# GpSimd sample-window copy pacing: a small scratch tile, its semaphore and an elementwise instruction at each pacing wait

A Trainium2 kernel in raw Bass, reviewed for correctness before it was run.

## The reference

~~~python
import math
import jax, jax.numpy as jnp
from jax import lax
import numpy as np
D_MODEL = 2048
BATCH = 1
SEQ = 256
DEPTH = 1
DEC_BATCH = 8
DEC_SEQ = 8
PAST_LEN = 2048
PAGE_SIZE = 128
HEAD_DIM = 128
H_FOX = 8
DIL_PAIRS = ((128, 1), (512, 4), (2048, 16))
N_GROUPS = 3
H_PER_GROUP = 4
H_DIL = N_GROUPS * H_PER_GROUP
N_BUCKETS = 32
MAX_DISTANCE = 2048
D_FF = -(-(8 * D_MODEL) // (3 * 256)) * 256
D_FOX = H_FOX * HEAD_DIM
D_DIL = H_DIL * HEAD_DIM
D_DIL_OUT = H_PER_GROUP * HEAD_DIM
IN_SPLITS = (D_FOX, 2 * D_FOX, 3 * D_FOX, 3 * D_FOX + H_FOX, 3 * D_FOX + H_FOX + D_DIL, 3 * D_FOX + H_FOX + 2 * D_DIL)
D_IN = 3 * D_FOX + H_FOX + 3 * D_DIL
Q_BLOCK = 128
ATTN_SCALE = HEAD_DIM ** -0.5
RMS_EPS = 1e-6
NEG_INF = -1e30
FORGET_BIAS_INIT = 7.0
kernel_name = 'fox_dilated_hybrid_step'
def rmsnorm(x, g):
    xf = x.astype(jnp.float32)
    y = xf * lax.rsqrt(jnp.mean(xf * xf, axis=-1, keepdims=True) + RMS_EPS)
    return (y * g.astype(jnp.float32)).astype(x.dtype)
def t5_bucket(dist):
    max_exact = N_BUCKETS // 2
    d_f = jnp.maximum(dist, 1).astype(jnp.float32)
    large = max_exact + (jnp.log(d_f / max_exact) / math.log(MAX_DISTANCE / max_exact) * (N_BUCKETS - max_exact)).astype(jnp.int32)
    return jnp.where(dist < max_exact, dist, jnp.minimum(large, N_BUCKETS - 1))
def swiglu(h, w_gate_up, w_down):
    gu = jnp.einsum('bsd,df->bsf', h, w_gate_up)
    g, u = jnp.split(gu, 2, axis=-1)
    return jnp.einsum('bsf,fd->bsd', jax.nn.silu(g) * u, w_down)
def project_in(h, w_in, b_forget):
    B, S, _ = h.shape
    proj = jnp.einsum('bsd,de->bse', h, w_in)
    q_f, k_f, v_f, f_logit, q_d, k_d, v_d = jnp.split(proj, IN_SPLITS, axis=-1)
    fox = lambda t: t.reshape(B, S, H_FOX, HEAD_DIM)
    dil = lambda t: t.reshape(B, S, N_GROUPS, H_PER_GROUP, HEAD_DIM)
    log_f = jax.nn.log_sigmoid((f_logit + b_forget).astype(jnp.float32))
    return fox(q_f), fox(k_f), fox(v_f), log_f, dil(q_d), dil(k_d), dil(v_d)
def fox_attend(q, k, v, bias_q, bias_k, q_pos, k_pos):
    s = jnp.einsum('bqhd,bshd->bhqs', q, k).astype(jnp.float32) * ATTN_SCALE
    s = s + jnp.transpose(bias_q, (0, 2, 1))[:, :, :, None] + jnp.transpose(bias_k, (0, 2, 1))[:, :, None, :]
    causal = k_pos[None, :] <= q_pos[:, None]
    s = jnp.where(causal[None, None], s, NEG_INF)
    p = jax.nn.softmax(s, axis=-1)
    return jnp.einsum('bhqs,bshd->bqhd', p.astype(v.dtype), v)
def fox_prompt(q, k, v, log_f):
    B, S = q.shape[:2]
    n_blk = S // Q_BLOCK
    c = jnp.cumsum(log_f, axis=1)
    k_pos = jnp.arange(S, dtype=jnp.int32)
    q_blocks = q.reshape(B, n_blk, Q_BLOCK, H_FOX, HEAD_DIM).swapaxes(0, 1)
    c_blocks = c.reshape(B, n_blk, Q_BLOCK, H_FOX).swapaxes(0, 1)
    starts = jnp.arange(n_blk, dtype=jnp.int32) * Q_BLOCK
    def body(args):
        q_blk, c_blk, start = args
        q_pos = start + jnp.arange(Q_BLOCK, dtype=jnp.int32)
        return fox_attend(q_blk, k, v, c_blk, -c, q_pos, k_pos)
    o = lax.map(body, (q_blocks, c_blocks, starts))
    return o.swapaxes(0, 1).reshape(B, S, H_FOX, HEAD_DIM)
def fox_sample(q, k_new, v_new, log_f_new, cache_k, cache_v, cache_logf, page_table):
    B, T = q.shape[:2]
    past_k = cache_k[page_table].reshape(B, -1, H_FOX, HEAD_DIM)
    past_v = cache_v[page_table].reshape(B, -1, H_FOX, HEAD_DIM)
    past_lf = cache_logf[page_table].reshape(B, -1, H_FOX).astype(jnp.float32)
    P = past_k.shape[1]
    k_all = jnp.concatenate([past_k, k_new.astype(past_k.dtype)], axis=1)
    v_all = jnp.concatenate([past_v, v_new.astype(past_v.dtype)], axis=1)
    g_new = jnp.cumsum(log_f_new, axis=1)
    past_suffix = jnp.flip(jnp.cumsum(jnp.flip(past_lf, axis=1), axis=1), axis=1) - past_lf
    bias_k = jnp.concatenate([past_suffix, -g_new], axis=1)
    q_pos = P + jnp.arange(T, dtype=jnp.int32)
    k_pos = jnp.arange(P + T, dtype=jnp.int32)
    return fox_attend(q, k_all, v_all, g_new, bias_k, q_pos, k_pos)
def dilated_group_attend(q, k_all, v_all, q_idx, window, dil, table_g):
    n_steps = window // dil + 1
    steps = jnp.arange(n_steps, dtype=jnp.int32)
    idx = q_idx[:, None] - steps[None, :] * dil
    valid = idx >= 0
    idx_c = jnp.maximum(idx, 0)
    kg = k_all[:, idx_c]
    vg = v_all[:, idx_c]
    rel = table_g[t5_bucket(steps * dil)]
    s = jnp.einsum('bqhd,bqnhd->bhqn', q, kg).astype(jnp.float32) * ATTN_SCALE
    s = s + rel.astype(jnp.float32).T[None, :, None, :]
    s = jnp.where(valid[None, None], s, NEG_INF)
    lse = jax.nn.logsumexp(s, axis=-1)
    p = jnp.exp(s - lse[..., None])
    o = jnp.einsum('bhqn,bqnhd->bqhd', p.astype(vg.dtype), vg)
    return o, jnp.transpose(lse, (0, 2, 1))
def combine_groups(outs, lses):
    w = jax.nn.softmax(jnp.stack(lses, axis=0), axis=0)
    o = jnp.stack(outs, axis=0)
    return jnp.einsum('gbqh,gbqhd->bqhd', w.astype(o.dtype), o)
def group_tables(rel_bias_table):
    return [rel_bias_table[:, g * H_PER_GROUP:(g + 1) * H_PER_GROUP] for g in range(N_GROUPS)]
def dilated_prompt(q_d, k_d, v_d, rel_bias_table):
    B, S = q_d.shape[:2]
    n_blk = S // Q_BLOCK
    tables = group_tables(rel_bias_table)
    k_groups = [k_d[:, :, g] for g in range(N_GROUPS)]
    v_groups = [v_d[:, :, g] for g in range(N_GROUPS)]
    q_blocks = q_d.reshape(B, n_blk, Q_BLOCK, N_GROUPS, H_PER_GROUP, HEAD_DIM).swapaxes(0, 1)
    starts = jnp.arange(n_blk, dtype=jnp.int32) * Q_BLOCK
    def body(args):
        q_blk, start = args
        q_idx = start + jnp.arange(Q_BLOCK, dtype=jnp.int32)
        outs, lses = [], []
        for g, (window, dil) in enumerate(DIL_PAIRS):
            o, l = dilated_group_attend(q_blk[:, :, g], k_groups[g], v_groups[g], q_idx, window, dil, tables[g])
            outs.append(o)
            lses.append(l)
        return combine_groups(outs, lses)
    o = lax.map(body, (q_blocks, starts))
    return o.swapaxes(0, 1).reshape(B, S, H_PER_GROUP, HEAD_DIM)
def dilated_sample(q_d, k_alls, v_alls, buf_lens, rel_bias_table):
    T = q_d.shape[1]
    tables = group_tables(rel_bias_table)
    outs, lses = [], []
    for g, (window, dil) in enumerate(DIL_PAIRS):
        q_idx = buf_lens[g] + jnp.arange(T, dtype=jnp.int32)
        o, l = dilated_group_attend(q_d[:, :, g], k_alls[g], v_alls[g], q_idx, window, dil, tables[g])
        outs.append(o)
        lses.append(l)
    return combine_groups(outs, lses)
def merge_out(h, o_fox, o_dil, w_gate, b_gate, w_o_fox, w_o_dil, w_out):
    B, S, _ = h.shape
    gates = jax.nn.sigmoid(jnp.einsum('bsd,de->bse', h, w_gate) + b_gate)
    g_fox, g_dil = jnp.split(gates, 2, axis=-1)
    y_fox = jnp.einsum('bse,ed->bsd', o_fox.reshape(B, S, D_FOX), w_o_fox)
    y_dil = jnp.einsum('bse,ed->bsd', o_dil.reshape(B, S, D_DIL_OUT), w_o_dil)
    return jnp.einsum('bse,ed->bsd', g_fox * y_fox + g_dil * y_dil, w_out)
def mixer_prompt(h, rel_bias_table, w_in, b_forget, w_gate, b_gate, w_o_fox, w_o_dil, w_out):
    q_f, k_f, v_f, log_f, q_d, k_d, v_d = project_in(h, w_in, b_forget)
    o_fox = fox_prompt(q_f, k_f, v_f, log_f)
    o_dil = dilated_prompt(q_d, k_d, v_d, rel_bias_table)
    y = merge_out(h, o_fox, o_dil, w_gate, b_gate, w_o_fox, w_o_dil, w_out)
    S = h.shape[1]
    win_rows = []
    for g, (window, _) in enumerate(DIL_PAIRS):
        keep = min(window, S)
        win_rows.append(k_d[:, S - keep:, g])
        win_rows.append(v_d[:, S - keep:, g])
    return y, (k_f, v_f, log_f), win_rows
def mixer_sample(h, cache_k, cache_v, cache_logf, page_table, win_k, win_v, rel_bias_table,
                 w_in, b_forget, w_gate, b_gate, w_o_fox, w_o_dil, w_out):
    q_f, k_f, v_f, log_f, q_d, k_d, v_d = project_in(h, w_in, b_forget)
    o_fox = fox_sample(q_f, k_f, v_f, log_f, cache_k, cache_v, cache_logf, page_table)
    k_alls = [jnp.concatenate([win_k[g], k_d[:, :, g].astype(win_k[g].dtype)], axis=1) for g in range(N_GROUPS)]
    v_alls = [jnp.concatenate([win_v[g], v_d[:, :, g].astype(win_v[g].dtype)], axis=1) for g in range(N_GROUPS)]
    buf_lens = [win_k[g].shape[1] for g in range(N_GROUPS)]
    o_dil = dilated_sample(q_d, k_alls, v_alls, buf_lens, rel_bias_table)
    y = merge_out(h, o_fox, o_dil, w_gate, b_gate, w_o_fox, w_o_dil, w_out)
    win_rows = []
    for g in range(N_GROUPS):
        win_rows.append(k_alls[g][:, -buf_lens[g]:])
        win_rows.append(v_alls[g][:, -buf_lens[g]:])
    return y, (k_f, v_f, log_f), win_rows
def finish_layer(x, m, g_post_mix, g_pre_ffn, g_post_ffn, w_gate_up, w_down):
    x = x + rmsnorm(m, g_post_mix)
    return x + rmsnorm(swiglu(rmsnorm(x, g_pre_ffn), w_gate_up, w_down), g_post_ffn)
def stack_layers(rows, i):
    return jnp.stack([r[i] for r in rows], axis=0)
def setup_inputs(seed: int = 0) -> dict:
    key = jax.random.key(seed)
    ks = jax.random.split(key, 32)
    f32 = jnp.float32
    n_pages = PAST_LEN // PAGE_SIZE
    n_used = DEC_BATCH * n_pages
    n_phys = n_used + max(1, n_used // 4)
    def nrm(k, shape, scale):
        return jax.random.normal(k, shape, f32) * scale
    win_lens = [min(w, PAST_LEN) for (w, _) in DIL_PAIRS]
    page_table = jax.random.permutation(ks[5], n_phys)[:n_used].reshape(DEC_BATCH, n_pages).astype(jnp.int32)
    return {
        'x_prompt': nrm(ks[0], (BATCH, SEQ, D_MODEL), 1.0),
        'x_sample': nrm(ks[1], (DEC_BATCH, DEC_SEQ, D_MODEL), 1.0),
        'cache_fox_k': nrm(ks[2], (DEPTH, n_phys, PAGE_SIZE, H_FOX, HEAD_DIM), 1.0),
        'cache_fox_v': nrm(ks[3], (DEPTH, n_phys, PAGE_SIZE, H_FOX, HEAD_DIM), 1.0),
        'cache_fox_logf': jax.nn.log_sigmoid(FORGET_BIAS_INIT + nrm(ks[4], (DEPTH, n_phys, PAGE_SIZE, H_FOX), 1.0)),
        'page_table': page_table,
        'cache_win1_k': nrm(ks[6], (DEPTH, DEC_BATCH, win_lens[0], H_PER_GROUP, HEAD_DIM), 1.0),
        'cache_win1_v': nrm(ks[7], (DEPTH, DEC_BATCH, win_lens[0], H_PER_GROUP, HEAD_DIM), 1.0),
        'cache_win2_k': nrm(ks[8], (DEPTH, DEC_BATCH, win_lens[1], H_PER_GROUP, HEAD_DIM), 1.0),
        'cache_win2_v': nrm(ks[9], (DEPTH, DEC_BATCH, win_lens[1], H_PER_GROUP, HEAD_DIM), 1.0),
        'cache_win3_k': nrm(ks[10], (DEPTH, DEC_BATCH, win_lens[2], H_PER_GROUP, HEAD_DIM), 1.0),
        'cache_win3_v': nrm(ks[11], (DEPTH, DEC_BATCH, win_lens[2], H_PER_GROUP, HEAD_DIM), 1.0),
        'rel_bias_table': nrm(ks[12], (N_BUCKETS, H_DIL), 0.5),
        'norm_pre_mix': 1.0 + nrm(ks[13], (DEPTH, D_MODEL), 0.1),
        'norm_post_mix': 1.0 + nrm(ks[14], (DEPTH, D_MODEL), 0.1),
        'norm_pre_ffn': 1.0 + nrm(ks[15], (DEPTH, D_MODEL), 0.1),
        'norm_post_ffn': 1.0 + nrm(ks[16], (DEPTH, D_MODEL), 0.1),
        'w_in': nrm(ks[17], (DEPTH, D_MODEL, D_IN), D_MODEL ** -0.5),
        'b_forget': FORGET_BIAS_INIT + nrm(ks[18], (DEPTH, H_FOX), 0.5),
        'w_gate': nrm(ks[19], (DEPTH, D_MODEL, 2 * D_MODEL), D_MODEL ** -0.5),
        'b_gate': nrm(ks[20], (DEPTH, 2 * D_MODEL), 0.1),
        'w_o_fox': nrm(ks[21], (DEPTH, D_FOX, D_MODEL), D_FOX ** -0.5),
        'w_o_dil': nrm(ks[22], (DEPTH, D_DIL_OUT, D_MODEL), D_DIL_OUT ** -0.5),
        'w_out': nrm(ks[23], (DEPTH, D_MODEL, D_MODEL), D_MODEL ** -0.5),
        'w_gate_up': nrm(ks[24], (DEPTH, D_MODEL, 2 * D_FF), D_MODEL ** -0.5),
        'w_down': nrm(ks[25], (DEPTH, D_FF, D_MODEL), D_FF ** -0.5),
    }
def reference(x_prompt, x_sample, cache_fox_k, cache_fox_v, cache_fox_logf, page_table,
              cache_win1_k, cache_win1_v, cache_win2_k, cache_win2_v, cache_win3_k, cache_win3_v,
              rel_bias_table, norm_pre_mix, norm_post_mix, norm_pre_ffn, norm_post_ffn,
              w_in, b_forget, w_gate, b_gate, w_o_fox, w_o_dil, w_out, w_gate_up, w_down):
    xp, xs = x_prompt, x_sample
    fox_p_rows, fox_s_rows, win_p_rows, win_s_rows = [], [], [], []
    for l in range(DEPTH):
        mix_w = (w_in[l], b_forget[l], w_gate[l], b_gate[l], w_o_fox[l], w_o_dil[l], w_out[l])
        ffn_w = (norm_post_mix[l], norm_pre_ffn[l], norm_post_ffn[l], w_gate_up[l], w_down[l])
        m_p, fox_p, win_p = mixer_prompt(rmsnorm(xp, norm_pre_mix[l]), rel_bias_table, *mix_w)
        xp = finish_layer(xp, m_p, *ffn_w)
        m_s, fox_s, win_s = mixer_sample(
            rmsnorm(xs, norm_pre_mix[l]), cache_fox_k[l], cache_fox_v[l], cache_fox_logf[l], page_table,
            [cache_win1_k[l], cache_win2_k[l], cache_win3_k[l]],
            [cache_win1_v[l], cache_win2_v[l], cache_win3_v[l]],
            rel_bias_table, *mix_w)
        xs = finish_layer(xs, m_s, *ffn_w)
        fox_p_rows.append(fox_p)
        fox_s_rows.append(fox_s)
        win_p_rows.append(win_p)
        win_s_rows.append(win_s)
    return (xp, xs,
            stack_layers(fox_p_rows, 0), stack_layers(fox_p_rows, 1), stack_layers(fox_p_rows, 2),
            stack_layers(fox_s_rows, 0), stack_layers(fox_s_rows, 1), stack_layers(fox_s_rows, 2),
            stack_layers(win_p_rows, 0), stack_layers(win_p_rows, 1), stack_layers(win_p_rows, 2),
            stack_layers(win_p_rows, 3), stack_layers(win_p_rows, 4), stack_layers(win_p_rows, 5),
            stack_layers(win_s_rows, 0), stack_layers(win_s_rows, 1), stack_layers(win_s_rows, 2),
            stack_layers(win_s_rows, 3), stack_layers(win_s_rows, 4), stack_layers(win_s_rows, 5))
_drawn_inputs = setup_inputs
def setup_inputs(seed=0):
    import zlib
    import numpy as np
    out = dict(_drawn_inputs(seed))
    spreads = {}
    factors = {'cache_fox_logf': 6.176}
    for name, (base, spread) in spreads.items():
        noise = np.random.default_rng([zlib.crc32(name.encode()), seed]).standard_normal(out[name].shape)
        drawn = base * np.exp(spread * noise) if base else spread * noise
        out[name] = __import__('jax').numpy.asarray(drawn.astype(out[name].dtype))
    for name, factor in factors.items():
        out[name] = (out[name] * factor).astype(out[name].dtype)
    return out
~~~

## The kernel before

This version passed the check below.

Parts that the change does not touch are left out, as marked.

~~~python
from contextlib import ExitStack
import numpy as np
import concourse.bass as bass
from concourse import mybir
F32 = mybir.dt.float32
F32R = mybir.dt.float32r
U32 = mybir.dt.uint32
I32 = mybir.dt.int32
ALU = mybir.AluOpType
ACT = mybir.ActivationFunctionType
AX = mybir.AxisListType.X
P = 128
DM = 2048
KT = DM // P
SEQ, DB, DT = 256, 8, 8
NS = DB * DT
T = SEQ + NS
HD = 128
HF, HG, NG = 8, 4, 3
HDIL = HG * NG
NB = 32
DFF = 5632
FB = DFF // P
KQ = 11
PAST, PAGE = 2048, 128
NPG = PAST // PAGE
DIL = ((128, 1), (512, 4), (2048, 16))
SCALE = HD ** -0.5
EPS = 1e-6
NEG = -1e30
KO = HF + HG
NQ = HF + HDIL
KPG = NPG + 1 + 2 + 4
U_FQ, U_FK, U_FV = 0, 8, 16
U_DQ, U_DK, U_DV = 24, 36, 48
U_GATE = 60
U_O = U_GATE + 2 * KT
U_OUT = U_O + KT
U_UP = U_OUT + KT
U_DOWN = U_UP + 2 * FB
U_END = U_DOWN + 4 * KT
C_ID, C_REV, C_UP, C_LOW, C_CAUSAL, C_UPB, C_BLK, C_SEL, C_END = 0, 128, 256, 384, 512, 640, 704, 768, 864
# ... lines 43 to 79 left out
SPICK = NG * DT * (P + NS)
NPICK = SPICK + NG * 384
# ... lines 82 to 98 left out
def build(nc, I, O, scratch):
    with ExitStack() as ctx:
        sem_names = []
        def sem(name):
            sem_names.append(name)
            return ctx.enter_context(nc.semaphore(name))
# ... lines 105 to 119 left out
        cols = sb("cols", [P, 96], F32, C0 + 1024)
        stat = sb("stat", [P, 16], F32, C0 + 1408)
        M0 = C0 + 1536
        sT = sb("sT", [P, 2 * NQ, NS], F32, M0)
        sV = sb("sV", [NS, NQ, HD], F32, M0 + 10240)
        o_hi = sb("o_hi", [P, HF + HG, T], F32R, M0 + 20480)
        o_lo = sb("o_lo", [P, HF + HG, T], F32R, M0 + 35840)
        X0 = M0 + 51200
        pT = sb("pT", [P, 24, SEQ], F32, X0)
        pV = sb("pV", [P, 2, 12, HD], F32, X0 + 24576)
        Y0 = X0 + 24576 + 12288
        x_nat = sb("x_nat", [P, 3, DM], F32, X0)
        xT0 = sb("xT0", [P, KT, T], F32, X0 + 24576)
        picks = sb("picks", [NB + 1, NPICK], F32, M0 + 20480)
        tables = sb("tables", [NB + 1, HDIL], F32, M0)
        rvec = sb("rvec", [HG, NG, 384], F32, M0 + 64)
        colraw = sb("colraw", [96, P], F32, M0 + 4672)
        sq = sb("sq", [P, 2, T], F32, M0 + 5184)
        rstd = sb("rstd", [P, T], F32, M0 + 7744)
        ntmp = sb("ntmp", [P, 2, 4, T], F32, M0 + 9024)
        k_stage = sb("k_stage", [P, 2, 3, 256], F32, Y0)
        v_stage = sb("v_stage", [P, 2, T], F32, Y0 + 6144)
        lf = sb("lf", [P, 3, 8], F32, Y0 + 8704)
        lfw = sb("lfw", [P, 8, 24], F32, Y0 + 8800)
        wf = sb("wf", [P, KT, 8], F32, Y0 + 9568)
        wf_hi = sb("wf_hi", [P, KT, 8], F32R, Y0 + 10080)
        wf_lo = sb("wf_lo", [P, KT, 8], F32R, Y0 + 10592)
        bfb = sb("bfb", [P, 8], F32, Y0 + 11104)
        upper = sb("upper", [P, P], F32, Y0 + 11136)
        causal = sb("causal", [P, P], F32, Y0 + 11648)
        upb = sb("upb", [NS, NS], F32, Y0 + 12160)
        cTd = sb("cTd", [8, HF, SEQ], F32, X0 + 16384)
        cTs = sb("cTs", [8, SEQ], F32, Y0 + 5120)
        negones = sb("negones", [8, P], F32, Y0 + 6144)
        pr = sb("pr", [P, NG, 384], F32, Y0)
        f_pt = sb("f_pt", [P, 384], F32, Y0 + 1536)
        f_q = sb("f_q", [P, SEQ], F32, Y0 + 3072)
        f_v = sb("f_v", [P, 2, HD], F32, Y0 + 4096)
        d_pt = sb("d_pt", [P, 384], F32, Y0 + 4608)
        d_v = sb("d_v", [P, 2, HD], F32, Y0 + 6144)
        d_q = sb("d_q", [P, NG, SEQ], F32, Y0 + 7168)
        d_h = sb("d_h", [P, NG, SEQ], F32, Y0 + 10240)
        rev = sb("rev", [P, P], F32, Y0 + 13312 + 32)
        sbias = sb("sbias", [P, 96], F32, Y0 + 13856 + 0)
        nbias = sb("nbias", [NS, 96], F32, Y0 + 14240)
        gkeep = sb("gkeep", [NS, 8], F32, Y0 + 14624)
        Z = X0
        kraw = sb("kraw", [P, 3, 1024], F32, B0)
        vraw = sb("vraw", [P, 3, 1024], F32, B0 + 12288)
        kt_hi = sb("kt_hi", [P, 2, 1024], F32R, B0 + 24576)
        kt_lo = sb("kt_lo", [P, 2, 1024], F32R, B0 + 32768)
        v_hi = sb("v_hi", [P, 2, 1024], F32R, B0 + 40960)
        v_lo = sb("v_lo", [P, 2, 1024], F32R, B0 + 98304)
        fs = sb("fs", [64, PAST + NS], F32, B0 + 49152)
        pt = sb("pt", [P, NPG, P], F32R, B0 + 57600)
        pg = sb("pg", [P, 840], F32R, B0 + 65792)
        ds_ = sb("ds_", [32, NG * (P + NS)], F32, B0 + 69152)
        qf_hi = sb("qf_hi", [P, 576], F32R, B0 + 75552)
        qf_lo = sb("qf_lo", [P, 576], F32R, B0 + 77856)
        qd_hi = sb("qd_hi", [P, 1664], F32R, B0 + 80160)
        qd_lo = sb("qd_lo", [P, 1664], F32R, B0 + 86816)
        of = sb("of", [P, 1024], F32, B0 + 32768)
        od = sb("od", [64, 512], F32, B0 + 36864)
        pn = sb("pn", [NS, 160], F32, B0 + 97568)
        fm = sb("fm", [64, 16], F32, B0 + 98208)
        dm = sb("dm", [32, 4], F32, B0 + 98272)
        bx = sb("bx", [P, NPG, HF, DT], F32, B0 + 93472)
        sn_b = sb("sn_b", [NS, 160], F32, Y0 + 15040)
        sn = sb("sn", [NS, DB, NQ, DT], F32, Y0 + 4096)
        bk = sb("bk", [P, HF, DB, NPG], F32, Y0 + 9216)
        tab = sb("tab", [1, P], I32, Y0 + 13344)
        sel = sb("sel", [P, 96], F32, Y0 + 14656)
        blk = sb("blk", [NS, NS], F32, Z + 12832)
        lfp = sb("lfp", [P, 1024], F32, Z)
        lft = sb("lft", [P, HF, DB, NPG], F32, Z + 4096)
        lfs = sb("lfs", [P, HF, DB, NPG], F32, Z + 8192)
        low = sb("low", [P, P], F32, Z + 12288)
        tcol = sb("tcol", [P, 1], U32, Z + 12800)
        gates = sb("gates", [P, 2 * KT, T], F32, X0)
        mtmp = sb("mtmp", [P, 2, 2, T], F32, M0)
        outT = sb("outT", [P, KT, T], F32, X0)
        xT = sb("xT", [P, KT, T], F32, X0 + 20480)
        q_hi = sb("q_hi", [P, KQ, T], F32R, M0)
        q_lo = sb("q_lo", [P, KQ, T], F32R, M0 + 14080)
        a_hi = sb("a_hi", [P, KQ, T], F32R, B0)
        a_lo = sb("a_lo", [P, KQ, T], F32R, B0 + 20480)
        hid = sb("hid", [P, FB, T], F32, M0 + 34560)
        yacc = sb("yacc", [P, KT, T], F32, M0 + 28160)
        sig = sb("sig", [P, 2, T], F32, M0 + 90880)
        gs = sb("gs", [P, 2, T], F32, M0 + 90880 + 2560)
        x1T = sb("x1T", [P, KT, T], F32, M0 + 48640)
        y_nat = sb("y_nat", [P, 3, DM], F32, M0 + 69120)
        ps = ctx.enter_context(nc.psum_tensor("ps", [P, 8, 512], F32))
        in_x, in_cols, in_pick, in_lf = sem("in_x"), sem("in_cols"), sem("in_pick"), sem("in_lf")
        neg_row = sem("neg_row")
        cols_t, cols_ok = sem("cols_t"), sem("cols_ok")
        x_tr, x_evd, x_eva = sem("x_tr"), sem("x_evd"), sem("x_eva")
        bias_mm, bias_ev, rvec_st, hank_st = sem("bias_mm"), sem("bias_ev"), sem("rvec_st"), sem("hank_st")
        sq_ready, ss_mm, rms_d, rms_a = sem("sq_ready"), sem("ss_mm"), sem("rms_d"), sem("rms_a")
        nrm_ready, nrm_hi, nrm_done = sem("nrm_ready"), sem("nrm_hi"), sem("nrm_done")
        xT_spill = sem("xT_spill")
        wf_h, wf_l, f_mm, lf_z, lf_exp, lf_ok, out_lf = [sem(x) for x in (
            "wf_h", "wf_l", "f_mm", "lf_z", "lf_exp", "lf_ok", "out_lf")]
        raw_ld = [sem("raw_ld0"), sem("raw_ld1")]
        hi_done, lo_done = sem("hi_done"), sem("lo_done")
        unit_done = sem("unit_done")
        acc_free = sem("acc_free")
        nat_t, nat_ev = sem("nat_t"), sem("nat_ev")
        k_out = [sem("k_out0"), sem("k_out1")]
        v_out = sem("v_out")
        vchain = sem("vchain")
        pa_pre, pa_cum, pa_free, pa_q, pa_v = sem("pa_pre"), sem("pa_cum"), sem("pa_free"), sem("pa_q"), sem("pa_v")
        pa_s, pa_m, pa_e, pa_p, pa_t, pa_c, pa_o = [sem(f"pa_{x}") for x in "smeptco"]
        pd_c, pd_h, pd_free, pd_q, pd_v = sem("pd_c"), sem("pd_h"), sem("pd_free"), sem("pd_q"), sem("pd_v")
        pd_s, pd_m, pd_e, pd_p, pd_t, pd_pc, pd_o = [sem(f"pd_{x}") for x in ("s", "m", "e", "p", "t", "pc", "o")]
        tab_ld, lfp_ld, lft_t, lft_ok, lfs_ok, bk_mm, sn_mm, pre_ok = [sem(x) for x in (
            "tab_ld", "lfp_ld", "lft_t", "lft_ok", "lfs_ok", "bk_mm", "sn_mm", "pre_ok")]
        k_ld = [sem(f"k_ld{i}") for i in range(3)]
        v_ld = [sem(f"v_ld{i}") for i in range(3)]
        tr_a, tr_b = sem("tr_a"), sem("tr_b")
        kh_a, kh_b, kl_a, kl_b = sem("kh_a"), sem("kh_b"), sem("kl_a"), sem("kl_b")
        v_h, v_l = sem("v_h"), sem("v_l")
        bx_ok, qb_ok, sc_done, new_tr, s_out = sem("bx_ok"), sem("qb_ok"), sem("sc_done"), sem("new_tr"), sem("s_out")
        f_max, d_max, f_exp, d_exp, p_ok = sem("f_max"), sem("d_max"), sem("f_exp"), sem("d_exp"), sem("p_ok")
        p_tr, p_hi, p_lo = sem("p_tr"), sem("p_hi"), sem("p_lo")
        pv_done, o_done, of_ok, od_ok, o_tr, o_ev = [sem(x) for x in ("pv_done", "o_done", "of_ok", "od_ok", "o_tr", "o_ev")]
        g_sig = sem("g_sig")
        xT_ld, x1_st, sg_done, q_h, q_l, x1_ld = [sem(x) for x in ("xT_ld", "x1_st", "sg_done", "q_h", "q_l", "x1_ld")]
        y_tr, y_evd, y_eva, y_out, win_out = sem("y_tr"), sem("y_evd"), sem("y_eva"), sem("y_out"), sem("win_out")
        w_in, w_gate, w_out = I["w_in"][0], I["w_gate"][0], I["w_out"][0]
        w_up, w_down = I["w_gate_up"][0], I["w_down"][0]
        def kblocks(w):
            return w.rearrange("(k p) n -> p k n", p=P)
        V_PAGES = range(KPG)
        SLOT_LOADS = [8, 8, 7]
        def ring_back(s):
            return 3 if s >= 3 else (2, 2, 5)[s]
        def kt_back(s):
            return 2 if s >= 2 else (1, 3)[s]
        def wait_pos(eng, s, value):
            if not isinstance(value, int) or value > 0:
                eng.wait_ge(s, value)
        def page_loaded(b, s):
            return b * (16 * SLOT_LOADS[s % 3]) + 16 * (s // 3 + 1)
        def n_b(b, s):
            return b * (KPG - 1) + (s if s <= NPG else s - 1)
        def residues(s):
            if s == NPG:
                return [(0, 0, 0, 0)]
            if s <= NPG + 2:
                return [(r, 1, (s - NPG - 1) * 2 + r, 1 + (s - NPG - 1) * 2 + r) for r in range(2)]
            return [(r, 2, (s - NPG - 3) * 2 + r, 5 + (s - NPG - 3) * 2 + r) for r in range(2)]
        def strided(t, offset, dims):
            a = t[:]
            return bass.AP(a.tensor, a.offset + offset, [list(a.ap[0])] + [list(d) for d in dims])
        LAG = 2
        block = ctx.enter_context(nc.Block())
        @block.sync
        def _(sp):
            sp.dma_start(ident[:], I["shape_consts"][:, C_ID:C_ID + P]).then_inc(in_cols, 16)
            for n, name in enumerate(("norm_pre_mix", "norm_post_mix", "norm_pre_ffn", "norm_post_ffn")):
                sp.dma_start(colraw[16 * n:16 * n + 16, :],
                             I[name][0].rearrange("(k p) -> k p", p=P)).then_inc(in_cols, 16)
            sp.dma_start(colraw[64:96, :], I["b_gate"][0].rearrange("(k p) -> k p", p=P)).then_inc(in_cols, 16)
            xp = I["x_prompt"][0].rearrange("(t p) d -> p t d", p=P)
            xs = I["x_sample"].rearrange("b t d -> (b t) d")
            sp.dma_start(x_nat[:, 0, :], xp[:, 0, :]).then_inc(in_x, 16)
            sp.dma_start(x_nat[:, 1, :], xp[:, 1, :]).then_inc(in_x, 16)
            sp.dma_start(x_nat[0:NS, 2, :], xs).then_inc(in_x, 16)
            def load_panel(slot, free, parts):
                wait_pos(sp, lo_done, free)
                for k0, src in parts:
                    sp.dma_start(raw[:, slot, k0:k0 + src.shape[1], :], src).then_inc(raw_ld[slot], 16)
            def cols_of(w, c, k0, k1):
                return kblocks(w)[:, k0:k1, bass.ds(c, 256)]
            def stream(u0, units, column):
                with sp.Fori(0, units // 4) as i:
                    for s in range(2):
                        w, c = column(i, s)
                        load_panel(s, i * 4 + (u0 + 2 * s - 2), [(0, cols_of(w, c, 0, 8)), (8, cols_of(w, c, 8, KT))])
            for s in range(2):
                load_panel(s, 0, [(0, cols_of(w_in, 256 * s, 0, 8)), (8, cols_of(w_in, 256 * s, 8, KT))])
            stream(4, U_DQ - 4, lambda i, s: (w_in, i * 512 + (512 + 256 * s)))
            stream(U_DQ, U_GATE - U_DQ, lambda i, s: (w_in, i * 512 + (3 * HF * HD + HF + 256 * s)))
            stream(U_GATE, 2 * KT, lambda i, s: (w_gate, i * 512 + 256 * s))
            sp.wait_ge(o_ev, DB)
            wof, wod = kblocks(I["w_o_fox"][0]), kblocks(I["w_o_dil"][0])
            with sp.Fori(0, KT // 4) as i:
                for s in range(2):
                    c = i * 512 + 256 * s
                    load_panel(s, i * 4 + (U_O + 2 * s - 2), [(0, wof[:, :, bass.ds(c, 256)]), (8, wod[:, :, bass.ds(c, 256)])])
            stream(U_OUT, KT, lambda i, s: (w_out, i * 512 + 256 * s))
            stream(U_UP, 2 * FB, lambda i, s: (w_up, i * 256 + DFF * s))
            for kq in range(4):
                k0 = kq * KQ
                with sp.Fori(0, KT // 4) as i:
                    for s in range(2):
                        c = i * 512 + 256 * s
                        load_panel(s, i * 4 + (U_DOWN + 16 * kq + 2 * s - 2),
                                   [(0, cols_of(w_down, c, k0, k0 + 8)), (8, cols_of(w_down, c, k0 + 8, k0 + KQ))])
            yp = O["y_prompt"][0].rearrange("(t p) d -> p t d", p=P)
            ys = O["y_sample"].rearrange("b t d -> (b t) d")
            for t in range(3):
                sp.wait_ge(y_evd, 2 * t + 2)
                sp.wait_ge(y_eva, 2 * t + 2)
                if t < 2:
                    sp.dma_start(yp[:, t, :], y_nat[:, t, :]).then_inc(y_out, 16)
                else:
                    sp.dma_start(ys, y_nat[0:NS, 2, :]).then_inc(y_out, 16)
            sp.wait_ge(y_out, 48)
        @block.gpsimd
        def _(pool):
            consts = I["shape_consts"]
            pool.memset(ones[:], 1.0).then_inc(neg_row, 1)
            pool.wait_ge(neg_row, 1)
            pool.memset(tables[NB:NB + 1, :], NEG).then_inc(neg_row, 1)
            pool.dma_start(picks[:], I["bucket_picks"]).then_inc(in_pick, 16)
# ... lines 337 to 371 left out
                pool.wait_ge(pa_free, h + 1)
                pool.tensor_copy(f_q[:], pT[:, bass.ds(h, 1), :].rearrange("p o n -> p (o n)")).then_inc(pa_q, 1)
                pool.tensor_copy(f_v[:], pV[:, :, bass.ds(h, 1), :].rearrange("p t o d -> p t (o d)")).then_inc(pa_v, 1)
            for g in range(NG):
                for s in range(2):
                    pool.wait_ge(nat_ev, 16 + 4 * g + 2 * s + 2)
                    kd = O[f"win{g + 1}_k_prompt"][0, 0].rearrange("(t p) h d -> p t (h d)", p=P)[:, :, 256 * s:256 * s + 256]
                    rows = k_stage[:, s, 2 - kd.shape[1]:2, :]
                    pool.dma_start(kd, rows).then_inc(k_out[s], 16)
                    pool.dma_start(scratch["kd"][:, 512 * g + 256 * s:512 * g + 256 * s + 256],
                                   k_stage[0:NS, s, 2, :]).then_inc(k_out[s], 16)
            pool.wait_ge(nat_ev, 40)
            for g in range(NG):
                vd = O[f"win{g + 1}_v_prompt"][0, 0].rearrange("(t p) h d -> p t (h d)", p=P)
                pool.dma_start(vd, pV[:, 2 - vd.shape[1]:2, HG * g:HG * g + HG, :].rearrange("p t h d -> p t (h d)")).then_inc(v_out, 16)
            pool.dma_start(scratch["vd"], sV[:, HF:NQ, :].rearrange("p h d -> p (h d)")).then_inc(v_out, 16)
            pool.wait_ge(out_lf, 32)
            pool.wait_ge(k_out[0], 160)
            pool.wait_ge(k_out[1], 160)
            pool.dma_start(rev[:], consts[:, C_REV:C_REV + P]).then_inc(pd_c, 16)
            pool.wait_ge(hank_st, 64)
            qg = pT[:, 0:HDIL, :].rearrange("p (g h) n -> p g h n", g=NG)
            with pool.Fori(0, HG) as h:
                pool.wait_ge(pd_free, h + 1)
                pool.dma_start(d_h[:], scratch["hankel"][bass.ds(h, 1)].rearrange("o p g n -> (o p) g n")).then_inc(pd_h, 16)
                pool.tensor_copy(d_q[:], qg[:, :, bass.ds(h, 1), :].rearrange("p g o n -> p g (o n)")).then_inc(pd_q, 1)
                for g in range(NG):
                    if g:
                        pool.wait_ge(pd_o, h * NG + g)
                    pool.tensor_copy(d_v[:], pV[:, :, bass.ds(h + HG * g, 1), :].rearrange("p t o d -> p t (o d)")).then_inc(pd_v, 1)
            pool.wait_ge(pd_free, HG + 1)
            pool.wait_ge(v_out, 16 * 6)
            flat = I["page_table"].rearrange("b n -> (b n)")
            pool.dma_start(tcol[:], flat.rearrange("(n o) -> n o", o=1).bitcast(U32)).then_inc(tab_ld, 16)
            pool.dma_start(tab[:], flat.rearrange("(o n) -> o n", o=1)).then_inc(tab_ld, 16)
            pool.dma_start(low[:], consts[:, C_LOW:C_LOW + P]).then_inc(tab_ld, 16)
            pool.dma_start(blk[:], consts[0:NS, C_BLK:C_BLK + NS]).then_inc(tab_ld, 16)
            pool.dma_start(sel[:], consts[:, C_SEL:C_END]).then_inc(tab_ld, 16)
            pool.wait_ge(tab_ld, 80)
            pool.indirect_dma_start(lfp[:], None, I["cache_fox_logf"][0].rearrange("n t h -> n (t h)"),
                                    bass.IndirectOffsetOnAxis(ap=tcol[:, 0:1], axis=0)).then_inc(lfp_ld, 16)
            pool.wait_ge(acc_free, U_O + 2)
            pages = [I[f"cache_fox_{x}"][0].rearrange("n t h d -> n t (h d)") for x in "kv"]
            wins = [[I[f"cache_win{g + 1}_{x}"][0].rearrange("b (p r) h d -> b p (r h d)", p=P) for g in range(NG)] for x in "kv"]
            def load_page(kv, b, s):
                dst = (kraw, vraw)[kv][:, s % 3, :]
                done = (k_ld, v_ld)[kv][s % 3]
                n = b * KPG + s
                back = n - ring_back(s)
                if kv and s >= 3:
                    pool.wait_ge(v_l, back + 1)
                elif kv:
                    pool.wait_ge(pv_done, back + 4)
                else:
                    wait_pos(pool, tr_a, back + 1)
                    back_b = n_b(b, s - 3) + (s - 3 != NPG) if s >= 3 else n_b(b, 0) - (1, 0, 2)[s]
                    wait_pos(pool, tr_b, back_b)
                if s < NPG:
                    page = pool.value_load(tab[0:1, bass.ds(b * NPG + s, 1)], min_val=0, max_val=I["cache_fox_k"].shape[1] - 1)
                    pool.dma_start(dst, pages[kv][bass.ds(page, 1)].rearrange("o t c -> t (o c)")).then_inc(done, 16)
                    return
                g, c, width = (0, 0, 512) if s == NPG else (1, (s - NPG - 1) * 1024, 1024) if s <= NPG + 2 else (2, (s - NPG - 3) * 1024, 1024)
                pool.dma_start(dst[:, 0:width], wins[kv][g][bass.ds(b, 1), :, c:c + width].rearrange("o p c -> p (o c)")).then_inc(done, 16)
            def load_pages(kb, vb):
                if kb is not None:
                    wait_pos(pool, sc_done, kb * KPG - (KPG - NPG))
                    wait_pos(pool, new_tr, kb)
                    pool.tensor_copy(sn_b[:], sn[:, bass.ds(kb, 1)].rearrange("p o h q -> p (o h q)"))
                    pool.tensor_copy(bx[:].rearrange("p g h q -> p h g q"), bk[:, :, bass.ds(kb, 1), :].rearrange("p h o g -> p h (o g)")
                                     .unsqueeze(3).broadcast_to([P, HF, NPG, DT])).then_inc(bx_ok, 1)
                for n in range(KPG + LAG):
                    if kb is not None and n < KPG:
                        load_page(0, kb, n)
                    if vb is not None and n >= LAG:
                        load_page(1, vb, n - LAG)
            load_pages(0, None)
            with pool.Fori(1, DB) as b:
                load_pages(b, b - 1)
            load_pages(None, DB - 1)
            pool.wait_ge(acc_free, U_OUT + 2)
            pool.dma_start(xT[:], scratch["xT"].rearrange("k p t -> p k t")).then_inc(xT_ld, 16)
            pool.wait_ge(nrm_done, 8)
            pool.dma_start(scratch["x1T"].rearrange("k p t -> p k t"), xT[:]).then_inc(x1_st, 16)
            def copy_piece(b, g, x, n, rows):
                size = rows * HG * HD
                src = I[f"cache_win{g + 1}_{x}"][0].rearrange("b w h d -> b (w h d)")[bass.ds(b, 1), DT * HG * HD + n * size:DT * HG * HD + (n + 1) * size]
                dst = O[f"win{g + 1}_{x}_sample"][0].rearrange("b w h d -> b (w h d)")[bass.ds(b, 1), n * size:(n + 1) * size]
                pool.dma_start(dst.rearrange("o (p n) -> (o p) n", p=P), src.rearrange("o (p n) -> (o p) n", p=P)).then_inc(win_out, 16)
            pieces = [(g, x, n, (w - DT) // (1, 2, 8)[g]) for g, (w, _) in enumerate(DIL) for n in range((1, 2, 8)[g]) for x in "kv"]
            n_win = DB * len(pieces)
            def copy_windows(b):
                for m, (g, x, n, rows) in enumerate(pieces):
                    if m == 0 or m * 18 // len(pieces) != (m - 1) * 18 // len(pieces):
                        pool.wait_ge(unit_done, b * 18 + (U_UP + 1 + m * 18 // len(pieces)))
                    copy_piece(b, g, x, n, rows)
            with pool.Fori(0, DB - 1) as b:
                copy_windows(b)
            pool.wait_ge(q_l, 3)
            pool.wait_ge(x1_st, 16)
            pool.dma_start(x1T[:], scratch["x1T"].rearrange("k p t -> p k t")).then_inc(x1_ld, 16)
            copy_windows(DB - 1)
            for g, (window, _) in enumerate(DIL):
                for x in "kv":
                    dst = O[f"win{g + 1}_{x}_sample"][0].rearrange("b w h d -> b w (h d)")[:, window - DT:window, :]
                    src = scratch[x + "d"].rearrange("(b t) c -> b t c", t=DT)[:, :, 512 * g:512 * g + 512]
                    pool.dma_start(dst, src).then_inc(win_out, 16)
                    n_win += 1
            pool.wait_ge(win_out, 16 * n_win)
        @block.tensor
        def _(pe):
            def unit(u, bank, x_hi, x_lo, blocks, slot, extra=None):
                pe.wait_ge(lo_done, u + 1)
                pe.wait_ge(acc_free, u + 1)
                for (k0, k1, bk_, xh, xl) in [(0, blocks, bank, x_hi, x_lo)] + (extra or []):
                    for k in range(k0, k1):
                        x_k = k - k0
                        pe.matmul(ps[:, bk_, 0:T], w_hi[:, slot, k, :], xh[:, x_k, :], start=(k == k0), stop=False)
                        pe.matmul(ps[:, bk_, 0:T], w_hi[:, slot, k, :], xl[:, x_k, :], start=False, stop=False)
                        mm = pe.matmul(ps[:, bk_, 0:T], w_lo[:, slot, k, :], xh[:, x_k, :], start=False, stop=(k == k1 - 1))
                mm.then_inc(unit_done, 1)
            def sum_squares(n):
                for k in range(KT):
                    pe.wait_ge(sq_ready, KT * n + k + 1)
                    pe.matmul(ps[:, 7, 0:T], ones[:], sq[:, k % 2, :], start=(k == 0), stop=(k == KT - 1)).then_inc(ss_mm, 1)
            pe.wait_ge(in_cols, 96)
            pe.transpose(ps[:, 7, 0:96], colraw[:], ident[0:96, 0:96]).then_inc(cols_t, 1)
            pe.wait_ge(in_x, 48)
            for n in range(12):
                t, q = divmod(n, 4)
                rows = P if t < 2 else NS
                if n >= 4:
                    pe.wait_ge(x_eva if n % 2 else x_evd, n // 2 - 1)
                for k in range(4):
                    mm = pe.transpose(ps[:, n % 4, rows * k:rows * k + rows],
                                      x_nat[0:rows, t, (4 * q + k) * P:(4 * q + k + 1) * P], ident[0:rows, 0:rows])
                mm.then_inc(x_tr, 1)
            pe.wait_ge(in_pick, 32)
            pe.wait_ge(neg_row, 2)
            rp = picks[:, SPICK:].rearrange("p (g n) -> p g n", g=NG)
            for g in range(NG):
                mm = pe.matmul(ps[0:HG, 4 + g, 0:384], tables[:, HG * g:HG * g + HG], rp[:, g, :], start=True, stop=True)
                mm.then_inc(bias_mm, 1)
            pe.wait_ge(bias_ev, 2)
            sp_ = picks[:, 0:SPICK].rearrange("p (g q n) -> p g q n", g=NG, q=DT)
            for g in range(NG):
                for q in range(DT):
                    mm = pe.matmul(ps[:, 4, 32 * g + q:32 * g + 32:8], sp_[:, g, q, 0:P], tables[:, HG * g:HG * g + HG], start=True, stop=True)
                    if g == 0 and q < 2:
                        mm.then_inc(nat_t, 1)
                    mm = pe.matmul(ps[0:NS, 5, 32 * g + q:32 * g + 32:8], sp_[:, g, q, P:P + NS], tables[:, HG * g:HG * g + HG], start=True, stop=True)
            mm.then_inc(bias_mm, 1)
            pe.wait_ge(cols_ok, 1)
            sum_squares(0)
            pe.wait_ge(nrm_done, 4)
            pe.wait_ge(wf_l, 1)
            for t in range(3):
                rows = P if t < 2 else NS
                tok = slice(t * P, t * P + rows)
                for k in range(KT):
                    o = ps[0:rows, 6, 8 * t:8 * t + 8]
                    pe.matmul(o, act_hi[:, k, tok], wf_hi[:, k, :], start=(k == 0), stop=False)
                    pe.matmul(o, act_hi[:, k, tok], wf_lo[:, k, :], start=False, stop=False)
                    mm = pe.matmul(o, act_lo[:, k, tok], wf_hi[:, k, :], start=False, stop=(k == KT - 1))
            mm.then_inc(f_mm, 1)
            def turn(kvn, u, c):
                pe.wait_ge(acc_free, u + 3)
                if not isinstance(kvn, int) or kvn >= 2:
                    pe.wait_ge(nat_ev, kvn - 1)
                for t in range(3):
                    rows = P if t < 2 else NS
                    mm = pe.transpose(ps[0:rows, 4 + c, P * t:P * t + P], v_stage[:, c, t * P:t * P + rows], ident[:])
                mm.then_inc(nat_t, 1)
            def qkv(u0, kv0, q_trips, kv_trips):
                with pe.Fori(0, q_trips) as i:
                    for k in range(4):
                        unit(i * 4 + (u0 + k), k, act_hi, act_lo, KT, k % 2)
                u1 = u0 + 4 * q_trips
                for k in range(4):
                    unit(u1 + k, k, act_hi, act_lo, KT, k % 2)
                    if k >= 2:
                        turn(kv0 + k - 2, u1 + k - 2, k % 2)
                with pe.Fori(1, kv_trips) as i:
                    for k in range(4):
                        unit(i * 4 + (u1 + k), k, act_hi, act_lo, KT, k % 2)
                        turn(i * 4 + (kv0 + k - 2), i * 4 + (u1 + k - 2), k % 2)
# ... lines 557 to 766 left out
        def _(act):
# ... lines 768 to 939 left out
            EXP_AT = {21: (0, 4), 22: (1,), 23: (2,), 24: (3,)}
# ... lines 941 to 995 left out
        def _(dve):
# ... lines 997 to 1008 left out
            def rms(n):
                dve.wait_ge(ss_mm, KT * n + KT)
                dve.tensor_scalar(rstd[:], ps[:, 7, 0:T], 1.0 / DM, EPS, ALU.mult, ALU.add).then_inc(rms_d, 1)
                dve.wait_ge(rms_a, n + 1)
                dve.reciprocal(rstd[:], rstd[:]).then_inc(rms_d, 1)
# ... lines 1014 to 1055 left out
            dve.tensor_tensor(z[:, 0:16].rearrange("p (t h) -> p t h", t=2), ps[:, 6, 0:16].rearrange("p (t h) -> p t h", t=2),
                              bfb[:].unsqueeze(1).broadcast_to([P, 2, 8]), ALU.add)
            link(dve.tensor_tensor(z[0:NS, 16:24], ps[0:NS, 6, 16:24], bfb[0:NS, :], ALU.add))
            dve.scalar_tensor_tensor(out=a, in0=z, scalar=-1.0, in1=z, op0=ALU.mult, op1=ALU.max).then_inc(lf_z, 1)
            dve.wait_ge(lf_exp, 1)
            link(dve.tensor_scalar(s1, e, 2.0, None, ALU.add))
            link(dve.reciprocal(s1, s1))
            link(dve.tensor_tensor(s1, s1, e, ALU.mult))
            link(dve.tensor_tensor(s2, s1, s1, ALU.mult))
            link(dve.tensor_scalar(p, s2, 1.0 / 15, None, ALU.mult))
            for n in (13, 11, 9, 7, 5, 3):
                link(dve.scalar_tensor_tensor(out=p, in0=p, scalar=1.0 / n, in1=s2, op0=ALU.add, op1=ALU.mult))
            link(dve.scalar_tensor_tensor(out=p, in0=p, scalar=1.0, in1=s1, op0=ALU.add, op1=ALU.mult))
            link(dve.tensor_scalar(z, z, 0.0, None, ALU.min))
            dve.scalar_tensor_tensor(out=lf[:].rearrange("p t h -> p (t h)"), in0=p, scalar=-2.0, in1=z,
                                     op0=ALU.mult, op1=ALU.add).then_inc(lf_ok, 1)
            def qkv(u0, kv0, n):
                trips = n // 4
# ... lines 1074 to 1144 left out
            for g in range(NPG - 2, -1, -1):
                link(dve.tensor_tensor(lfs[:, :, :, g:g + 1], lfs[:, :, :, g + 1:g + 2], lft[:, :, :, g + 1:g + 2], ALU.add))
            dve.engine_nop().then_inc(lfs_ok, 1)
            dve.wait_ge(sn_mm, 1)
# ... lines 1149 to 1152 left out
            for h0, n, bank in ((0, 8, 5), (8, 4, 6)):
                bias = nbias[:, 8 * h0:8 * h0 + 8 * n].rearrange("p (h q) -> p h q", q=DT)
                ins = dve.tensor_tensor(sn_h[:, HF + h0:HF + h0 + n],
                                        ps[0:NS, bank, 0:64 * n].rearrange("p (h b q) -> p h b q", h=n, b=DB),
                                        bias.unsqueeze(2).broadcast_to([NS, n, DB, DT]), ALU.add)
            link(ins)
            dve.tensor_tensor(sn_h, sn_h, blk[:].rearrange("p (b q) -> p b q", b=DB).unsqueeze(1).broadcast_to([NS, NQ, DB, DT]), ALU.add)
            dve.wait_ge(bk_mm, 1)
            for n in range(2):
# ... lines 1162 to 1164 left out
            def gate_trip(i, last):
                for k in range(4):
# ... lines 1167 to 1170 left out
                    dve.tensor_scalar(gates[:, bass.ds(i * 4 + k, 1), :].rearrange("p o n -> p (o n)"), ps[:, k, 0:T],
                                      cols[:, bass.ds(i * 4 + (k + 64), 1)], None, ALU.add).then_inc(acc_free, 1)
            with dve.Fori(0, 2 * KT // 4 - 1) as i:
                gate_trip(i, False)
# ... lines 1175 to 1208 left out
            def softmax_end(b):
                dve.wait_ge(s_out, b * 6 + 6)
                dve.tensor_reduce(dm[:, 0:1], ds_[:], AX, ALU.max, negate=True).then_inc(d_max, 1)
                dve.wait_ge(f_exp, b * 5 + 5)
                link(dve.tensor_reduce(fm[:, 6:7], fm[:, 8:13], AX, ALU.add))
                link(dve.reciprocal(fm[:, 7:8], fm[:, 6:7]))
                dve.tensor_scalar(fs[:], fs[:], fm[:, 7:8], None, ALU.mult).then_inc(p_ok, 1)
# ... lines 1216 to 1260 left out
            def merge_trip(i, last):
                for k in range(4):
# ... lines 1263 to 1267 left out
                    link(dve.tensor_tensor(a2, ps[:, 4 + k, 0:T], one(gates, e1 + KT), ALU.mult))
                    link(dve.tensor_tensor(a1, a1, a2, ALU.add))
                    link(dve.tensor_copy(one(act_hi, e1), a1))
                    dve.tensor_tensor(one(act_lo, e1), a1, one(act_hi, e1).bitcast(F32), ALU.subtract).then_inc(acc_free, 1)
# ... lines 1272 to 1280 left out
            def add_normed(n, src, c, dst):
                rms(n)
                for q in range(4):
# ... lines 1284 to 1286 left out
                    b4 = slice(4 * q, 4 * q + 4)
                    dve.tensor_tensor(dst[:, b4, :], dst[:, b4, :], src[:, b4, :], ALU.add).then_inc(nrm_done, 1)
                dve.wait_ge(nrm_done, 4 * n + 4)
            dve.wait_ge(xT_ld, 16)
# ... lines 1291 to 1308 left out
            def down_out(u, kq, e, k):
# ... lines 1310 to 1312 left out
                else:
                    dve.tensor_tensor(dst, dst, ps[:, k, 0:T], ALU.add).then_inc(acc_free, 1)
            dve.wait_ge(acc_free, U_DOWN + 2)
            quarter_lo(0)
# ... lines 1317 to 1342 left out
_INS = ['x_prompt', 'x_sample', 'cache_fox_k', 'cache_fox_v', 'cache_fox_logf', 'page_table',
# ... lines 1344 to 1346 left out
_OUTS = ([('y_prompt', (1, SEQ, DM)), ('y_sample', (DB, DT, DM)),
# ... lines 1348 to 1351 left out
_SCRATCH = {'xT': (KT, P, T), 'x1T': (KT, P, T), 'rvec': (HG, NG, 384),
            'hankel': (HG, P, NG, SEQ), 'kd': (NS, HDIL * HD), 'vd': (NS, HDIL * HD)}
def kernel(**inputs):
# ... lines 1355 to 1358 left out
    for name in _INS + ['shape_consts', 'bucket_picks']:
# ... lines 1360 to 1362 left out
        ins[name] = nc.dram_tensor(f"in_{name}", a.shape, mybir.dt.from_np(a.dtype), kind="ExternalInput").ap()
    for name, shape in _OUTS:
        outs[name] = nc.dram_tensor(f"out_{name}", shape, F32, kind="ExternalOutput").ap()
    for name, shape in _SCRATCH.items():
        scratch[name] = nc.dram_tensor(f"scratch_{name}", shape, F32, kind="Internal").ap()
# ... lines 1368 to 1371 left out
~~~

## The change

The GpSimd queue copies the sample window caches while the FFN streams, and it paces the copies by waiting on `unit_done`. The change places a one-element Pool engine instruction behind each pacing wait, so that the engine itself takes part in each step of the copy sequence. A two-word scratch tile, `tick`, is zeroed once behind its own semaphore. Each step then reads word 0 and writes word 1, and no result depends on it.

~~~diff
--- before.py
+++ after.py
@@ -206,8 +206,9 @@
         hid = sb("hid", [P, FB, T], F32, M0 + 34560)
         yacc = sb("yacc", [P, KT, T], F32, M0 + 28160)
         sig = sb("sig", [P, 2, T], F32, M0 + 90880)
         gs = sb("gs", [P, 2, T], F32, M0 + 90880 + 2560)
+        tick = sb("tick", [1, 2], F32, M0 + 99968)
         x1T = sb("x1T", [P, KT, T], F32, M0 + 48640)
         y_nat = sb("y_nat", [P, 3, DM], F32, M0 + 69120)
         ps = ctx.enter_context(nc.psum_tensor("ps", [P, 8, 512], F32))
         in_x, in_cols, in_pick, in_lf = sem("in_x"), sem("in_cols"), sem("in_pick"), sem("in_lf")
@@ -242,8 +243,9 @@
         bx_ok, qb_ok, sc_done, new_tr, s_out = sem("bx_ok"), sem("qb_ok"), sem("sc_done"), sem("new_tr"), sem("s_out")
         f_max, d_max, f_exp, d_exp, p_ok = sem("f_max"), sem("d_max"), sem("f_exp"), sem("d_exp"), sem("p_ok")
         p_tr, p_hi, p_lo = sem("p_tr"), sem("p_hi"), sem("p_lo")
         pv_done, o_done, of_ok, od_ok, o_tr, o_ev = [sem(x) for x in ("pv_done", "o_done", "of_ok", "od_ok", "o_tr", "o_ev")]
+        tick_ok = sem("tick_ok")
         g_sig = sem("g_sig")
         xT_ld, x1_st, sg_done, q_h, q_l, x1_ld = [sem(x) for x in ("xT_ld", "x1_st", "sg_done", "q_h", "q_l", "x1_ld")]
         y_tr, y_evd, y_eva, y_out, win_out = sem("y_tr"), sem("y_evd"), sem("y_eva"), sem("y_out"), sem("win_out")
         w_in, w_gate, w_out = I["w_in"][0], I["w_gate"][0], I["w_out"][0]
@@ -458,12 +460,15 @@
                 dst = O[f"win{g + 1}_{x}_sample"][0].rearrange("b w h d -> b (w h d)")[bass.ds(b, 1), n * size:(n + 1) * size]
                 pool.dma_start(dst.rearrange("o (p n) -> (o p) n", p=P), src.rearrange("o (p n) -> (o p) n", p=P)).then_inc(win_out, 16)
             pieces = [(g, x, n, (w - DT) // (1, 2, 8)[g]) for g, (w, _) in enumerate(DIL) for n in range((1, 2, 8)[g]) for x in "kv"]
             n_win = DB * len(pieces)
+            pool.memset(tick[:], 0.0).then_inc(tick_ok, 1)
+            pool.wait_ge(tick_ok, 1)
             def copy_windows(b):
                 for m, (g, x, n, rows) in enumerate(pieces):
                     if m == 0 or m * 18 // len(pieces) != (m - 1) * 18 // len(pieces):
                         pool.wait_ge(unit_done, b * 18 + (U_UP + 1 + m * 18 // len(pieces)))
+                        pool.tensor_tensor(tick[:, 1:2], tick[:, 0:1], tick[:, 0:1], ALU.add)
                     copy_piece(b, g, x, n, rows)
             with pool.Fori(0, DB - 1) as b:
                 copy_windows(b)
             pool.wait_ge(q_l, 3)
~~~

## The check

The check is the build for the chip, then a run in the instruction-level simulator with its race detector on. The run must end, and the outputs must be finite and agree with the reference within bounds. The ways it can end:

A. it passes
B. a data race: two accesses to the same memory (SBUF, PSUM or DRAM) that nothing orders, a PSUM bank conflict among them
C. a semaphore race: a wait that different increments can meet, or an increment or clear that is not ordered with a wait and can change what the wait sees
D. deadlock or hang: instructions wait on each other for ever, whether the build finds the cycle, the simulator stops, or the run times out
E. NaN or inf turns up in an output or on the way
F. wrong values: finite, but they differ from the reference by more than the check allows
G. a read of memory that was never written or still holds another tile's data, or an access out of bounds
H. the build refuses the kernel: no space, an operand or instruction that the hardware rules do not allow, or a check of the builder such as low-precision accumulation
I. the chip stops the program with an error

## The review, before the run

**Least trusted place: the repeated write of `tick[:, 1:2]`.**
- `pieces` has (1 + 2 + 8) · 2 = 22 entries. `m * 18 // 22` takes 18 distinct values, so each trip issues 18 adds.
- Seven `Fori` trips and one final call give 144 adds, all writing the same 4 bytes.
- None has a `then_inc`. The wait between two adds is on `unit_done`, which the PE raises and which says nothing about the previous add. Only Pool program order separates them.
- This is a pure write after write. Sources are always word 0 and the destination is always word 1, so no add reads what another wrote.
- The tile is one partition, so every write belongs to Q7 core 0. The Trainium skill's page "GPSIMD Engine Reference" describes the danger between consecutive Pool instructions as one core reading partitions that a different core wrote. That cannot happen here.
- Every add writes 0 + 0 = 0, so order cannot change a value.
- The remaining risk is a detector that demands a semaphore even for same-engine overwrites. The visible code neither confirms nor excludes that.
- `link(...)` on the Vector engine shows that same-engine read-after-write is taken seriously. PE accumulation overwrites PSUM with no semaphore between matmuls.

**Memset to first add.** `pool.memset(tick[:], 0.0).then_inc(tick_ok, 1)` followed by `pool.wait_ge(tick_ok, 1)` orders the read of word 0 and the first overwrite of word 1. Both words are initialised, so no NaN is read.

**Address of `tick`.** It sits at M0 + 99968, which is Y0 + 11904 because Y0 = M0 + 88064.
- Earlier tenants there are `causal` (Y0 + 11648 to 12160), `d_h` (Y0 + 10240 to 13312) and `bk` (Y0 + 9216 to 13312).
- The last is `bk`. `tick` covers `bk[0, 5, 2, 0:2]`, which Pool's own `bx` copy last reads at b = 2.
- Before the memset, Pool has passed `sc_done` waits of later batches, `acc_free` at `U_OUT + 2`, `xT_ld`'s consumers and `nrm_done >= 8`. The Vector writes and Pool reads of `bk` are long finished.

**Later tenants.** None of the later FFN or output buffers reaches M0 + 99968:
- `hid` ends at M0 + 90880.
- `gates` and `xT` end at M0 + 92160.
- `y_nat` ends at M0 + 93696.
- `gs` ends at M0 + 96000.
- `x1T` and `yacc` lie lower.

**Space.** `sn_b` already reaches Y0 + 15680 = M0 + 103744, so `tick` lies below an address the passing version uses. The offset and the +4 slice are 4-byte aligned.

**Semaphores.** `tick_ok` has one producer, one increment and one wait at 1, outside the loop. It is a separate name, so no existing count moves. The visible declarations come to about 120, below the 256 on the core, of which some are reserved. The `unit_done` thresholds are unchanged: `b * 18 + (U_UP + 1 + ...)`.

**Deadlock.** The new wait follows its own increment on the same queue and needs no other engine. The adds wait on nothing new. Pool still reaches `q_l`, `x1_st` and the `x1T` load in the same order.

**Operand rules.** A GpSimd `tensor_tensor` with two fp32 SBUF inputs of one element is ordinary. Both inputs are the same AP in partition 0, and no PSUM is touched. Reading SBUF can contend with Vector work on the shared port, but that is a delay only.

**Values and outputs.** `tick` is never stored or used. The DMAs in `copy_piece`, their sources and destinations, and the final `win_out` count of `16 * n_win` are unchanged. A slower Pool queue cannot change their contents.

**Loop mechanics.** The add uses static addresses inside `pool.Fori`, so no register expression is added.

The address overlap, initial read, semaphore count and queue order close. Only the strictness of the check on same-engine overwrites stays open, and the hardware description favours safe ordering.

A 60%, B 34%, C 1%, D 1%, E 0.5%, F 0.5%, G 1%, H 1.5%, I 0.5%

Forecast: A

## The result

The version failed with a data race.

~~~text
RaceCondition: Single-core race (core 0)
WRITE(tick_142) without proper synchronization with prior op WRITE(tick_142) which is Pool instruction #479, but this WRITE is only synchronized with Pool instructions through #477.
Prior Instruction I-2177 :  PL TensorTensor wait:S[unit_done]>=R[Pool_tmp_2174] out=[dt.float32@tick_142_set+1:[[2, 1], [1, 1]]] in=[dt.float32@tick_142_set:[[2, 1], [1, 1]], dt.float32@tick_142_set:[[2, 1], [1, 1]]] op=AluOpType.add 
Current Instruction I-2191 :  PL TensorTensor wait:S[unit_done]>=R[Pool_tmp_2188] out=[dt.float32@tick_142_set+1:[[2, 1], [1, 1]]] in=[dt.float32@tick_142_set:[[2, 1], [1, 1]], dt.float32@tick_142_set:[[2, 1], [1, 1]]] op=AluOpType.add 
~~~

## The repair

A later version passed the same check. Against the failing version:

~~~diff
--- before.py
+++ after.py
@@ -459,21 +459,23 @@
                 src = I[f"cache_win{g + 1}_{x}"][0].rearrange("b w h d -> b (w h d)")[bass.ds(b, 1), DT * HG * HD + n * size:DT * HG * HD + (n + 1) * size]
                 dst = O[f"win{g + 1}_{x}_sample"][0].rearrange("b w h d -> b (w h d)")[bass.ds(b, 1), n * size:(n + 1) * size]
                 pool.dma_start(dst.rearrange("o (p n) -> (o p) n", p=P), src.rearrange("o (p n) -> (o p) n", p=P)).then_inc(win_out, 16)
             pieces = [(g, x, n, (w - DT) // (1, 2, 8)[g]) for g, (w, _) in enumerate(DIL) for n in range((1, 2, 8)[g]) for x in "kv"]
             n_win = DB * len(pieces)
             pool.memset(tick[:], 0.0).then_inc(tick_ok, 1)
             pool.wait_ge(tick_ok, 1)
             def copy_windows(b):
                 for m, (g, x, n, rows) in enumerate(pieces):
-                    if m == 0 or m * 18 // len(pieces) != (m - 1) * 18 // len(pieces):
-                        pool.wait_ge(unit_done, b * 18 + (U_UP + 1 + m * 18 // len(pieces)))
-                        pool.tensor_tensor(tick[:, 1:2], tick[:, 0:1], tick[:, 0:1], ALU.add)
+                    unit = m * 18 // len(pieces)
+                    if m == 0 or unit != (m - 1) * 18 // len(pieces):
+                        pool.wait_ge(unit_done, b * 18 + (U_UP + 1 + unit))
+                        pool.wait_ge(tick_ok, b * 18 + (1 + unit))
+                        pool.tensor_tensor(tick[:, 1:2], tick[:, 0:1], tick[:, 0:1], ALU.add).then_inc(tick_ok, 1)
                     copy_piece(b, g, x, n, rows)
             with pool.Fori(0, DB - 1) as b:
                 copy_windows(b)
             pool.wait_ge(q_l, 3)
             pool.wait_ge(x1_st, 16)
             pool.dma_start(x1T[:], scratch["x1T"].rearrange("k p t -> p k t")).then_inc(x1_ld, 16)
             copy_windows(DB - 1)
             for g, (window, _) in enumerate(DIL):
                 for x in "kv":
~~~

## Why

**The fault.** It sits in one line of the change:

`pool.tensor_tensor(tick[:, 1:2], tick[:, 0:1], tick[:, 0:1], ALU.add)`

Each time this line is issued it writes the same four bytes, word 1 of `tick` in partition 0. It carries no `then_inc`, so no semaphore records that the write has finished, and nothing in the printed code waits for it before the next add.

**What stands between two adds.** The next add is preceded by `pool.wait_ge(unit_done, ...)`. The increments of `unit_done` come from the PE, through `mm.then_inc(unit_done, 1)` in `unit`. The PE cannot wait for an add that signals nothing, so this wait says nothing about the earlier write. The `copy_piece` DMAs between two adds signal `win_out`, which Pool first awaits after the last call.

**How the message arises.** The tool counts, for the current write, how far along its own engine's instructions it is synchronized.
- The memset on `tick` is covered, because it increments `tick_ok` and Pool waits for 1. After it, no Pool compute instruction in this stretch signals anything.
- The earlier add is Pool instruction #479 and the later one is covered only through #477, so the write-write pair is reported.
- It fits the code that #477 is the memset, but the text does not say so.
- Both named instructions take their threshold from a register (`R[Pool_tmp_2174]`, `R[Pool_tmp_2188]`), which fits the `Fori` body, where `b` is a loop value. The message does not give the trip.

**How many pairs.** `pieces` has 22 entries, and `m * 18 // 22` takes every value from 0 to 17, so a call issues 18 adds. Seven loop trips and the final call make 144 adds, hence 143 successive overwrites of one word with the same gap.

**The repair.** Two lines remove the fault:
- `.then_inc(tick_ok, 1)` on the add makes its completion visible.
- `pool.wait_ge(tick_ok, b * 18 + (1 + unit))` waits for it.

The arithmetic closes exactly. The memset gives 1. Add number n, counted from 0, has n = 18b + unit and waits for n + 1, which is the memset plus all n earlier adds. In the final call b = 7, so the waits run from 127 to 144, and the total after the last add is 145. Each wait asks for every increment issued before it, so it cannot be met while the previous add is unfinished, and it cannot ask for one that comes later.

This is a real ordering of the two writes, not a change that hides the access from the checker. Naming `unit` only spares writing the expression again. The memset, its own wait and the `unit_done` thresholds are unchanged. The repaired version passed with `tick` at the same address, so placement, initial values and the extra Pool work were not at fault.

**Not settled.** The version before the change, with neither the tile nor the add, passed. The evidence does not show whether alternating between words would also pass (not run).

## On a chip

By the code, harm is unlikely: every add writes 0 + 0, the sources are never overwritten after the memset, and no visible line reads word 1, so either order leaves the same bytes. The Trainium skill's GPSIMD Engine Reference says that consecutive Pool instructions are not a barrier between Q7 cores, but `tick` is in partition 0, which one core serves, so the stale cross-core read it describes does not arise. No chip run is shown.

## The review in hindsight

The review found the exact place and stated the cause: "None has a `then_inc`" and "Only Pool program order separates them." It put 34% on B but forecast A.

The step that went wrong is "the hardware description favours safe ordering". The check includes a race detector, and the question was whether anything orders the two writes for that detector. Two arguments answered a different question. "Every add writes 0 + 0 = 0, so order cannot change a value" concerns output values. The core-0 argument concerns the hardware.

The comparison "PE accumulation overwrites PSUM with no semaphore between matmuls" carried a case from the matrix engine over to Pool without checking that the same rule holds there.

The review also said that "The visible code neither confirms nor excludes that". The change itself leaned one way: between the memset and the first add, both on Pool, it places `.then_inc(tick_ok, 1)` and `pool.wait_ge(tick_ok, 1)`. That pair shows that Pool order is not taken for granted on this tile. Asking what signal plays the same part between the first add and the second finds none.

The address map, the semaphore count and the loop count of 144 adds were right.

## What to carry to other kernels

In a hand-synchronized kernel, program order on one engine did not satisfy the race detector for two Pool writes to the same word. When a change adds a compute instruction, other than a PE matmul, that repeats on a fixed scratch address, look for an increment on it or on a later compute instruction of its engine and a wait that covers it before the next issue, or for an explicit drain, even if no result uses the value. A wait on another engine's semaphore orders the overwrite only if the increment it waits for comes after a wait, direct or through other engines, for the earlier write. For a wait inside a loop, recount the increments and check that the threshold cannot be reached before the write it is meant to cover has finished, and that it does not ask for an increment that comes later.
